# A change to a kernel

A Trainium2 kernel in Tile. Each change is traced through the code before it is run; then its result is given, and at the end why.

## The inputs

From the reference program:

~~~python
D_MODEL = 1024
BATCH = 1
SEQ = 256
DEPTH = 1
CHUNK = 64
Q_BLOCK = 128
EPS = 1e-6
D_FF = 2816
N_MOD = 9
MLA_HEADS = 8
MLA_Q_RANK = 768
MLA_KV_RANK = 256
MLA_NOPE = 128
MLA_ROPE = 64
MLA_V = 128
ROPE_THETA = 10000.0
GDN_HEADS = 8
GDN_DK = 128
GDN_DV = 128
CONV_W = 4
N_BRANCH = 2
IN_SPLITS = (MLA_Q_RANK, MLA_KV_RANK, MLA_ROPE, GDN_HEADS * GDN_DK, GDN_HEADS * GDN_DK, GDN_HEADS * GDN_DV, GDN_HEADS, GDN_HEADS, GDN_HEADS * GDN_DV, N_BRANCH * D_MODEL)
D_IN = sum(IN_SPLITS)
DEPTH_2 = 2
PLE_DIM = 256
SC_WIDTH = D_MODEL
SC_KERNEL = 3
SSM_INNER = 2 * D_MODEL
SSM_HEADDIM = 64
SSM_HEADS = SSM_INNER // SSM_HEADDIM
SSM_GROUPS = 4
SSM_STATE = 128
SSM_CONV = 4
SSM_CHUNK = 128
SSM_CONV_DIM = SSM_INNER + 2 * SSM_GROUPS * SSM_STATE
PROJ_SIZES = (SC_WIDTH, SC_WIDTH, SC_WIDTH,
              SSM_INNER, SSM_CONV_DIM, SSM_HEADS,
              D_MODEL, D_MODEL)
PROJ_DIM = sum(PROJ_SIZES)
PROJ_SPLITS = tuple(int(v) for v in np.cumsum(PROJ_SIZES)[:-1])
def setup_inputs(seed=0):
    out = dict(first_inputs(seed))
    for name, value in second_inputs(seed + 1).items():
        if name != "x":
            out[name + "_2"] = value
    return out
def setup_inputs(seed=0):
    import zlib
    import numpy as np
    out = dict(_drawn_inputs(seed))
    spreads = {}
    factors = {'b_ada': 4.859,
     'g_ffn1': 5.027,
     'g_mix': 4.327,
     'g_q_lat': 8.0,
     'g_kv_lat': 8.0,
     'a_log': 3.646,
     'g_gdn_out': 6.224,
     'g_ffn2': 4.767,
     'm_conv_b_2': 3.576,
     'm_D_2': 2.981,
     'ple_norm_2': 5.355}
    for name, (base, spread) in spreads.items():
        noise = np.random.default_rng([zlib.crc32(name.encode()), seed]).standard_normal(out[name].shape)
        drawn = base * np.exp(spread * noise) if base else spread * noise
        out[name] = __import__('jax').numpy.asarray(drawn.astype(out[name].dtype))
    for name, factor in factors.items():
        out[name] = (out[name] * factor).astype(out[name].dtype)
    return out
~~~

## The kernel

This version passes the check below. Parts that the changes do not touch are left out, as marked.

~~~python
from collections import deque
from contextlib import ExitStack
import numpy as np
import concourse.bass as bass
import concourse.tile as tile
from concourse import mybir
F32 = mybir.dt.float32
F32R = mybir.dt.float32r
AF = mybir.ActivationFunctionType
ALU = mybir.AluOpType
AX = mybir.AxisListType
D = 1024
S = 256
KD = D // 128
# ... lines 15 to 21 left out
    def __init__(self, name, src, layer, k0, kc, cols, ada=None):
        self.name, self.src, self.layer, self.k0, self.kc, self.cols = name, src, layer, k0, kc, cols
# ... lines 24 to 26 left out
def ffn_gate_up(name, wg, wu, layer, between):
    out = []
    for c in range(KF):
        cols = np.arange(c * 128, c * 128 + 128)
# ... lines 31 to 34 left out
def ffn_down(name, wd, layer):
    out = []
    for c in range(KD):
        cols = np.arange(c * 128, c * 128 + 128)
# ... lines 39 to 41 left out
def dense(name, src, layer, kc, cols):
    out = []
    for c in range(len(cols) // 128):
        for k0 in range(0, kc, 8):
            out.append(Unit(name, src, layer, k0, min(8, kc - k0), cols[c * 128:c * 128 + 128]))
    return out
# ... lines 48 to 63 left out
class Net:
# ... lines 65 to 67 left out
        self.S, self.V, self.T = (Engine(self, e, k) for e, k in ((nc.scalar, "act"), (nc.vector, "dve"), (nc.tensor, "pe")))
        self.G = nc.gpsimd
        self.t = {"act": 0.0, "dve": 0.0, "pe": 0.0}
        self.when = {}
# ... lines 72 to 77 left out
        self.tmp = pool("tmp", 2)
        self.one = pool("one", 1)
        self.pm = pool("pm", 4, space=bass.MemoryType.PSUM)
        self.pb = pool("pb", 4, space=bass.MemoryType.PSUM)
# ... lines 82 to 95 left out
        self.left = [g[2] for g in self.groups]
# ... lines 97 to 100 left out
        self.half = {}
        self.late = []
        self.bg = []
        self.width = 1
        self.ada_acc = {}
    def clock(self, key, name, a, k):
# ... lines 107 to 111 left out
        if key == "pe":
            one = name == "transpose" or (a[2] if len(a) > 2 else k["rhs"]).dtype == F32R
# ... lines 114 to 125 left out
    def col(self, key, i=0, p=128):
        c = self.par_at[key] + i
        return self.par[0:p, c:c + 1]
    def mul2(self, out, a, b):
        self.V.tensor_tensor(out=out, in0=a, in1=b, op=ALU.mult)
    def add2(self, out, a, b):
        self.V.tensor_tensor(out=out, in0=a, in1=b, op=ALU.add)
    def stt(self, out, a, s, b, op0=ALU.mult, op1=ALU.add):
        self.V.scalar_tensor_tensor(out=out, in0=a, scalar=s, in1=b, op0=op0, op1=op1)
    def act_(self, out, in_, f, **kw):
        self.S.activation(out, in_, f, **kw)
    def split(self, h, l, x):
        self.act_(h, x, AF.Copy)
        self.V.tensor_tensor(out=l, in0=x, in1=h, op=ALU.subtract)
    def split_g(self, h, l, x, g):
        self.act_(h, x, AF.Copy, scale=g)
        self.stt(l, x, g, h, ALU.mult, ALU.subtract)
    def load(self):
        while self.n_dma < len(self.groups) and (self.n_dma < RB or self.left[self.n_dma - RB] == 0):
            off, size, _ = self.groups[self.n_dma]
# ... lines 146 to 165 left out
    def lo(self):
# ... lines 167 to 178 left out
        self.left[g] -= 1
        if self.left[g] == 0:
# ... lines 181 to 201 left out
    def ahead(self, least=1):
        for _ in range(least):
            self.step()
        while self.can_hi():
            self.step()
    def take(self, name, n=1):
        out = []
        for r in range(self.pos, self.pos + n):
            i = self.order[r]
            assert self.plan[i].name == name, (self.plan[i].name, name)
            self.upto(i)
            self.t["pe"] = max(self.t["pe"], self.done_at.pop(i, 0) + 200)
            out.append((i, self.plan[i], *self.ready[i]))
        return out
    def release(self, units):
        for i, *_ in units:
            del self.ready[i]
        self.pos += len(units)
        self.ahead(len(units))
    def pump(self, force=False):
        for g in self.bg[:self.width]:
            if force or self.t["pe"] >= self.when.get(g, 0):
                if next(g, StopIteration) is StopIteration:
                    self.bg.remove(g)
# ... lines 226 to 231 stand in the diff
    def defer(self, gen):
        while len(self.late) >= 3:
            for _ in self.late.pop(0):
                pass
        self.late.append(gen)
    def evolve(self):
        for g in list(self.late):
            if next(g, StopIteration) is StopIteration:
                self.late.remove(g)
    def flush(self):
        while self.late:
            self.evolve()
    def mm3(self, ps, wh, wl, x, start, stop):
        xh, xl = x
        self.T.matmul(ps, wh, xh, start=start, stop=False, skip_group_check=True)
        self.T.matmul(ps, wh, xl, start=False, stop=False, skip_group_check=True)
        self.T.matmul(ps, wl, xh, start=False, stop=stop, skip_group_check=True)
    def blocks(self, units, j=0):
        out, k = [], 0
        for _, u, h, l in units:
            for i in range(u.kc):
                out.append((h[:, i, j * 128:j * 128 + 128], l[:, i, j * 128:j * 128 + 128]))
        return out
    def products(self, jobs, mov, late=False):
        K = len(mov)
        split = K - 1 if late else K
        for a, b in ((0, split), (split, K)):
            for ps, blk, first in jobs:
                for k in range(a, b):
                    self.mm3(ps, *blk[k], mov[k], start=(k == 0 and first), stop=(k == K - 1))
                    if k % 2 and not late:
                        self.pump()
    def dense(self, name, n, mov, evac, late=0, per=1):
        c, K = 0, len(mov)
        while c < n:
            if c < late:
                units = self.take(name, 2)
                pss = [self.pm.tile([128, 512], F32, tag="mm", name="mm")[:, 0:S] for _ in range(2)]
                self.products([(pss[i], self.blocks(units[i:i + 1]), True) for i in range(2)], mov, late=True)
                self.pump()
                for i in range(2):
                    self.defer(evac(c + i, pss[i]))
                self.release(units)
                c += 2
                continue
            ps = self.pm.tile([128, 512], F32, tag="mm", name="mm")[:, 0:S]
            k = 0
            for i in range(per):
                units = self.take(name, 1)
                blk = self.blocks(units)
                for j, w in enumerate(blk):
                    self.mm3(ps, *w, mov[k], start=k == 0, stop=k == K - 1)
                    k += 1
                    if j % 2:
                        self.pump()
                self.pump()
                if i == per - 1:
                    self.defer(evac(c, ps))
                self.release(units)
            c += 1
    def init_state(self):
        a = self.act
        self.x = a.tile([128, KD, S], F32, tag="x", name="x")
        self.xh = a.tile([128, KD, S], F32R, tag="xh", name="xh")
        self.xl = a.tile([128, KD, S], F32R, tag="xl", name="xl")
        self.mov = [(self.xh[:, k], self.xl[:, k]) for k in range(KD)]
        self.ones = self.const.tile([128, 128], F32, name="ones")
        self.eps = self.const.tile([128, 1], F32, name="eps")
# ... lines 300 to 305 left out
    def square_in(self, c, x):
        if c == 0:
            self.acc = self.tmp.tile([128, S], F32, tag="acc", name="acc")
            self.act_(self.acc, x, AF.Square)
        else:
            sq = self.tmp.tile([128, S], F32, tag="sq", name="sq")
# ... lines 312 to 314 left out
    def rstd(self, dim, tag="R", bias=None):
        ps = self.pb.tile([128, 512], F32, tag="bg", name="rs")
        self.T.matmul(ps[:, 0:S], self.ones, self.acc, start=True, stop=True)
        r = self.tmp.tile([128, S], F32, tag="rt", bufs=1, name="rt")
        self.act_(r, ps[:, 0:S], AF.Sqrt, scale=1.0 / dim, bias=self.eps[:, 0:1] if bias is None else bias)
        R = self.tmp.tile([128, S], F32, tag=tag, name=tag)
# ... lines 321 to 324 left out
            self.alt = self.act.tile([128, 16, S], F32R, tag="E", name="alt")
# ... lines 326 to 328 left out
        self.act_(h, x, AF.Copy, scale=self.col(g, c))
# ... lines 330 to 335 left out
        self.R = self.rstd(D)
        return
        yield
    def ffn(self, name, scale, then, R=None, fill=None):
        hh = [self.act.tile([128, 16, S], F32R, tag="A", name="hh"),
              self.act.tile([128, 12, S], F32R, tag="C", name="hm")]
        hl = self.act.tile([128, 16, S], F32R, tag="B", name="hl")
        H = [(hh[0][:, c], hl[:, c]) if c < 16 else (hh[1][:, c - 16], hh[1][:, c - 10]) for c in range(KF)]
        def evac(c, ps):
            if R is not None:
                t = self.tmp.tile([128, 2, S], F32, tag="gu4", name="gu")
# ... lines 347 to 350 left out
            sg = self.tmp.tile([128, S], F32, tag="sg", bufs=3, name="sg")
            self.act_(sg, t[:, 0], AF.Silu)
            yield
            hf = self.tmp.tile([128, S], F32, tag="hf", bufs=3, name="hf")
# ... lines 355 to 357 left out
            self.V.tensor_tensor(out=H[c][1], in0=hf, in1=H[c][0], op=ALU.subtract)
        for c in range(KF):
            u = self.take(name + "_gu", 2)
            ps = self.pm.tile([128, 2, S], F32, tag="mm", name="mm")
            self.products([(ps[:, j], self.blocks(u[j:j + 1]), j == 0) for j in range(2)], self.mov, late=c == 0)
# ... lines 363 to 365 left out
        def evac2(c, ps):
            s = scale if isinstance(scale, float) else scale[:, c:c + 1]
            self.stt(self.x[:, c], ps, s, self.x[:, c])
            yield
            yield from then(c)
        self.flush()
        st = None if fill is None else self.fill_begin(*fill)
        self.dense(name + "_d", KD, H, evac2, per=3)
        self.flush()
        if st is not None:
            self.fill(fill[0], st)
    def times_R(self, out, ps):
        self.mul2(out, ps, self.R)
    def taps(self, t, dst, w, n, m, j0, bias=None):
        a = self.tmp.tile([128, S], F32, tag="hf", bufs=3, name="cva")
        last = self.col(w, (n - 1) * m + j0)
        if bias is None:
            self.act_(a, t, AF.Copy, scale=last)
        else:
            self.act_(a, t, AF.Identity, scale=last, bias=bias)
        yield
        for i in range(n - 2, -1, -1):
            sh = n - 1 - i
            self.stt(a[:, sh:S], t[:, 0:S - sh], self.col(w, i * m + j0), a[:, sh:S])
        yield
        dst(a)
    def softplus_rows(self, out, x):
        T = lambda n: self.tmp.tile([128, S], F32, tag=n, bufs={"sg": 3, "hf": 3, "rt": 1}.get(n, 2), name="sp" + n)
        e, u, c, r = T("sg"), T("hf"), T("sq"), T("rt")
        self.act_(e, x, AF.Abs)
        yield
        self.act_(e, e, AF.Exp, scale=-1.0)
        yield
        self.V.tensor_scalar(u, e, 1.0, None, ALU.add)
        self.stt(c, u, -1.0, e, ALU.add, ALU.subtract)
        self.V.reciprocal(r, u)
        self.mul2(c, c, r)
        yield
        self.act_(u, u, AF.Ln)
        yield
        self.V.tensor_tensor(out=u, in0=u, in1=c, op=ALU.subtract)
        self.stt(out, x, 0.0, u, ALU.max, ALU.add)
# ... lines 408 to 429 stand in the diff
            V.tensor_scalar(t, t, self.col(n + "dtb"), None, ALU.add)
            yield
            dt = self.one.tile([128, S], F32, tag="dt", name="dt")
            na = self.one.tile([128, 1], F32, tag="na", name="na")
            self.act_(na, self.col(n + "al"), AF.Exp)
            yield from self.softplus_rows(dt, t)
            V.tensor_scalar(na, na, -1.0, None, ALU.mult)
            ac = self.one.tile([128, S], F32, tag="ac", name="ac")
            dl = self.tmp.tile([128, S], F32, tag="sq", name="dl")
            V.tensor_scalar(t, dt, na[:, 0:1], None, ALU.mult)
            for i in range(2):
                V.tensor_tensor_scan(ac[:, i * 128:i * 128 + 128], self.ones, t[:, i * 128:i * 128 + 128],
                                     initial=0.0, op0=ALU.mult, op1=ALU.add)
            V.tensor_scalar(dl[:, 0:128], ac[:, 0:128], ac[:, 127:128], None, ALU.subtract)
            hf = self.tmp.tile([128, S], F32R, tag="hf", bufs=3, name="hf")
# ... lines 445 to 609 stand in the diff
            self.mul2(t, bc[:, c], ps)
            yield
            self.add2(t, t, bc[:, 8 + c])
            self.act_(mg[:, c], t, AF.Copy)
            yield
            V.tensor_tensor(out=mg[:, 8 + c], in0=t, in1=mg[:, c], op=ALU.subtract)
        def evac_o(c, ps):
# ... lines 617 to 646 stand in the diff
        self.dense(n + "_o", 8, [(mg[:, k], mg[:, 8 + k]) for k in range(8)], evac_o, late=2)
        self.flush()
    def consts(self):
        c = self.aps["const"]
        self.ct = self.const.tile([128, 416], F32, name="ct")
        self.nc.gpsimd.dma_start(out=self.ct, in_=c[:, 0:416])
        self.ident = self.ct[:, 0:128]
        self.mle = self.ct[:, 128:256]
        self.mgt = self.ct[:, 288:416]
        self.sel = self.const.tile([128, 32], F32R, name="sel")
        self.act_(self.sel, self.ct[:, 256:288], AF.Copy)
    def table(self, a):
        t = self.one.tile([128, 896], F32, tag="k1", name="k1")
        self.nc.gpsimd.dma_start(out=t, in_=self.aps["const"][:, a:a + 896])
        return t
    def ada_piece(self, u, src):
        seg, part = u.ada
        if part == 0:
            self.ada_acc[seg] = self.tmp.tile([128, 1024], F32, tag="gu4", name="ada")
        acc = self.ada_acc[seg]
        for i in range(2):
            k = 2 * part + i
            w = src[:, i * 1024:i * 1024 + 1024]
            if k == 0:
                self.V.tensor_scalar(acc, w, self.cact[:, 0:1], None, ALU.mult)
            else:
                self.stt(acc, w, self.cact[:, k:k + 1], acc)
        if part == 3:
            self.bg.insert(0, self.ada_end(seg, self.ada_acc.pop(seg)))
    def ada_end(self, seg, acc):
        if seg > 1:
            yield
        ps = self.pb.tile([128, 512], F32, tag="bg", name="ada")
        for j in range(8):
            self.T.matmul(ps[:, j:j + 1], acc[:, j * 128:j * 128 + 128], self.ones[:, 0:1], start=True, stop=True)
        o = self.ada[:, seg * 8:seg * 8 + 8]
        b = self.par_at["b_ada"] + seg * 8
        self.add2(o, ps[:, 0:8], self.par[:, b:b + 8])
        kind = seg % 3
        if kind == 1:
            g = self.par_at[("g_ffn1", "g_mix", "g_ffn2")[seg // 3]]
            self.stt(o, o, 1.0, self.par[:, g:g + 8], ALU.add, ALU.mult)
        if seg in (2, 8):
            self.V.tensor_scalar(o, o, 0.5, None, ALU.mult)
    def adac(self, seg, c):
        return self.ada[:, seg * 8 + c:seg * 8 + c + 1]
    def x_scaled(self, seg, tag):
        def then(c):
            if c == 0:
                self.y = self.act.tile([128, KD, S], F32, tag=tag, name="y")
            self.act_(self.y[:, c], self.x[:, c], AF.Copy, scale=self.adac(seg, c))
# ... lines 698 to 709 left out
        h = self.tmp.tile([128, 4, S], F32R, tag="gu4", name="ph")
# ... lines 711 to 718 left out
            ps = [self.pm.tile([128, 512], F32, tag="mm", name="mm") for _ in range(2)]
# ... lines 720 to 729 left out
    def mixer1(self, then):
        V, T = self.V, self.T
        k1 = self.table(416)
        att, cos, sin = k1[:, 0:384], k1[:, 384:640], k1[:, 640:896]
        lat = self.act.tile([128, 16, S], F32R, tag="A", name="lat")
        qn = self.act.tile([128, 18, S], F32, tag="B", name="qn")
        kv = self.act.tile([128, 18, S], F32, tag="C", name="kv")
        ek = self.act.tile([128, 16, S], F32, tag="E", name="ek")
        om = self.act.tile([128, 16, S], F32R, tag="D", name="om")
# ... lines 739 to 741 left out
        sc = self.one.tile([128, 8, 8], F32, tag="cT", name="gsc")
        def evac_lat(o, n, g, tag):
            def f(c, ps):
                self.act_(lat[:, o + c], ps, AF.Copy, scale=self.col(g, c))
                self.stt(lat[:, 8 + o + c], ps, self.col(g, c), lat[:, o + c], ALU.mult, ALU.subtract)
                yield from self.square_in(c, ps)
                if c == n - 1:
                    yield
                    self.bg.insert(0, late(n, tag))
            return f
        def late(n, tag):
            acc = self.acc
            setattr(self, tag, self.rstd(n * 128, tag="R"))
            if tag == "Rk":
                ps = self.pb.tile([128, 512], F32, tag="bg", name="rkt")
# ... lines 757 to 763 left out
            t = self.tmp.tile([128, S], F32, tag="hf", bufs=3, name="rp")
# ... lines 765 to 767 left out
            t = self.tmp.tile([128, S], F32, tag="hf", bufs=3, name="rp")
# ... lines 769 to 772 left out
            t = self.tmp.tile([128, S], F32, tag="sg", bufs=3, name="pe")
# ... lines 774 to 778 left out
                o = [self.tmp.tile([128, S], F32, tag="sq", name="ko") for _ in range(2)]
# ... lines 780 to 785 left out
            x = self.tmp.tile([128, S], F32, tag="acc", name="ab")
# ... lines 787 to 789 left out
            be = self.tmp.tile([128, S], F32, tag="cm", bufs=1, name="be")
# ... lines 791 to 796 left out
        def columns():
            ps = self.pb.tile([128, 512], F32, tag="bg", name="gcol")
            for i in range(2):
                T.transpose(ps[:, i * 128:i * 128 + 128], gb[:, i * 128:i * 128 + 128], self.ident)
            for i in range(2):
                V.tensor_copy(sc[:, i], ps[:, i * 128:i * 128 + 8])
                V.tensor_copy(sc[:, 2 + i], ps[:, i * 128 + 32:i * 128 + 40])
            yield
            yield
            ps = self.pb.tile([128, 512], F32, tag="bg", name="gdec")
            T.matmul(ps[:, 0:16], self.mle, sc[:, 0:2].rearrange("p a b -> p (a b)"), start=True, stop=True)
            T.matmul(ps[:, 16:24], self.mgt, sc[:, 0], start=True, stop=True)
            self.act_(sc[:, 4:7].rearrange("p a b -> p (a b)"), ps[:, 0:24], AF.Exp)
            yield
            V.tensor_scalar(sc[:, 7], sc[:, 5], -1.0, None, ALU.mult)
# ... lines 812 to 816 left out
            t = self.tmp.tile([128, S], F32, tag="sg", bufs=3, name="uq")
# ... lines 818 to 826 left out
        def attend(i):
            hs = (2 * i, 2 * i + 1)
            scale = 192.0 ** -0.5
            pss = []
            for h in hs:
                ps = self.pb.tile([128, 512], F32, tag="bg", name="sc")
# ... lines 833 to 840 left out
            p = self.tmp.tile([128, 1024], F32, tag="gu4", name="p")
# ... lines 842 to 864 left out
                ps = self.pb.tile([128, 512], F32, tag="bg", name="pt")
# ... lines 866 to 870 left out
            ps = self.pb.tile([128, 512], F32, tag="bg", name="o")
# ... lines 872 to 887 left out
        for j in range(2):
            u = self.take("m1_uv", 1)
            _, _, h, l = u[0]
            for t in range(2):
                ps = self.pm.tile([128, 512], F32, tag="mm", name="mm")
                q = slice(t * 128, t * 128 + 128)
                for k in range(2):
                    xh, xl = lat[:, 6 + k, q], lat[:, 14 + k, q]
# ... lines 896 to 903 left out
        self.drain()
        gt = self.act.tile([128, 16, S], F32, tag="A", name="gt")
        def evac_gate(o):
            def f(c, ps):
                self.act_(gt[:, o + c], ps, AF.Sigmoid)
                yield
            return f
        self.width = 2
# ... lines 912 to 916 left out
        self.drain()
# ... lines 918 to 920 left out
        yg = self.act.tile([128, 16, S], F32R, tag="E", name="yg")
# ... lines 922 to 924 left out
        I = lambda t, i: t[:, i * 128:i * 128 + 128]
        def evac_head(h):
            P, o = gs[(h // 2) % 2], (h % 2) * 256
            def f(c, ps):
                if c < 3:
                    dst = P[:, c, o:o + 256]
                    yield from self.taps(ps, lambda a: self.act_(dst, a, AF.Silu), "w_conv", 4, 24, (8, 16, 0)[c] + h)
                else:
                    self.act_(P[:, 8, o:o + 256], ps, AF.Silu)
                    zd[h] = True
                    yield
                if c == 2 and h % 2:
                    yield
                    self.bg.append(gdn(h // 2))
            return f
        def gdn(gi):
            P = gs[gi % 2]
            kf, vf, qf, kt, nv, w5, w6, w7, z = (P[:, i] for i in range(9))
            scr = self.tmp.tile([128, 1024], F32, tag="gu4", name="scr")
# ... lines 944 to 947 left out
            bank = lambda nm: self.pb.tile([128, 512], F32, tag="bg", name=nm)
# ... lines 949 to 1014 left out
            st = bank("st")
# ... lines 1016 to 1038 left out
            mm = lambda o, a, b, first, last: T.matmul(o, a, b, start=first, stop=last, skip_group_check=True)
# ... lines 1040 to 1074 left out
            t = self.tmp.tile([128, S], F32, tag="sg", bufs=3, name="mg")
# ... lines 1076 to 1093 left out
        self.drain()
        self.width = 1
        mg = self.act.tile([128, 16, S], F32R, tag="D", name="mg")
        self.dense("m1_og", 8, [(yg[:, k], yg[:, 8 + k]) for k in range(8)], evac_og)
        self.flush()
        st = self.fill_begin(1, "A")
# ... lines 1100 to 1108 left out
                ps = self.pm.tile([128, 512], F32, tag="mm", name="mm")[:, 0:S]
# ... lines 1110 to 1115 left out
    def ple(self, l, then):
        n = "p%d" % l
        pp = self.act.tile([128, 8, S], F32, tag="D", name="pp")
        self.nc.gpsimd.dma_start(out=pp.rearrange("p a b -> p (a b)"), in_=self.pp[l])
        def evac_g(c, ps):
            t = self.tmp.tile([128, S], F32, tag="sg", bufs=3, name="pg")
            self.times_R(t, ps)
            yield
            self.act_(t, t, AF.Sigmoid)
            yield
            self.mul2(t, t, pp[:, c])
            self.add2(self.x[:, c], self.x[:, c], t)
            yield from then(c)
        self.dense(n + "_g", 8, [(self.alt[:, k], self.alt[:, 8 + k]) for k in range(8)], evac_g, late=2)
        self.flush()
    def x_first(self, g):
        ga, gf = self.par_at[g], self.par_at["g_final"]
        def then(c):
# ... lines 1134 to 1143 left out
            if c == 0:
                self.acc = self.tmp.tile([128, S], F32, tag="acc", name="acc")
                self.acc2 = self.tmp.tile([128, S], F32, tag="acc", name="acc2")
# ... lines 1147 to 1149 left out
            else:
                sq = self.tmp.tile([128, S], F32, tag="sq", name="sq")
# ... lines 1152 to 1167 left out
    def x_last(self, c):
        if c == 0:
            self.y = self.act.tile([128, KD, S], F32, tag="A", name="y")
        yield from self.square_in(c, self.x[:, c])
        self.act_(self.y[:, c], self.x[:, c], AF.Copy, scale=self.col("final_norm_2", c))
    def finish(self, out):
        R = self.rstd(D)
        for c in range(KD):
            self.mul2(self.y[:, c], self.y[:, c], R)
            self.nc.sync.dma_start(out=out[:, c], in_=self.y[:, c])
    def start(self):
        nc = self.nc
        self.c = self.one.tile([128, 8], F32, name="c")
# ... lines 1181 to 1186 left out
        self.act_(self.cact, self.c, AF.Silu)
        for c in range(KD):
            self.defer(self.square_in(c, self.x[:, c]))
        self.flush()
        self.R = self.rstd(D)
        self.upto(3)
        self.drain()
        y = self.y = self.act.tile([128, KD, S], F32, tag="D", name="y")
        for c in range(KD):
            self.act_(y[:, c], self.x[:, c], AF.Copy, scale=self.adac(1, c))
            self.G.tensor_tensor(out=y[:, c], in0=y[:, c], in1=self.R, op=ALU.mult)
        self.upto(7)
        self.drain()
        for c in range(KD):
            self.shifted(c, 0)
        self.ahead()
        self.consts()
def const_table():
    f = np.float32
    i = np.arange(128)
    a, b = i[:, None], i[None, :]
    sel = np.zeros((128, 32), f)
    sel[np.arange(64), np.arange(64) % 32] = 1.0
    parts = [np.eye(128, dtype=f), (a <= b).astype(f), sel, (a > b).astype(f)]
    q, k = np.arange(256)[:, None] // 64, np.arange(256)[None, :] // 64
    m = np.where(k <= q, 0.0, -1e30).astype(f)
    pos = np.arange(S, dtype=f)
    inv = (f(10000.0) ** (-np.arange(0, 64, 2, dtype=f) / f(64))).astype(f)
    ang = (pos[None, :] * inv[:, None]).astype(f)
    parts += [m[0:128, 0:128], m[128:256], np.tile(np.cos(ang), (4, 1)).astype(f), np.tile(np.sin(ang), (4, 1)).astype(f)]
    for s in (1, 2, 4, 8, 16, 32, 64):
        parts.append(((a // (2 * s) == b // (2 * s)) & (a % (2 * s) < s) & (b % (2 * s) >= s)).astype(f))
    return np.ascontiguousarray(np.concatenate(parts, 1))
def mixer2_plan(l):
    n = "m%d" % l
# ... lines 1222 to 1230 stand in the diff
    return [Unit("ada", "w_ada", 0, 2 * p, 2, np.arange(g * 1024, g * 1024 + 1024), ada=(g, p)) for g in segs for p in range(4)]
def wide(name, src, layer, kc, cols):
    return [Unit(name, src, layer, 0, kc, cols[a:a + 512]) for a in range(0, len(cols), 512)]
def mix(units, extra, every=1, start=0):
    out, extra = [], list(extra)
    for i, u in enumerate(units):
        out.append(u)
        if i >= start and (i - start) % every == 0 and extra:
            out.append(extra.pop(0))
    return out + extra
def mixer1_plan():
    r = np.arange
    W = lambda nm, cols: dense("m1" + nm, "w_in", 0, KD, cols)
    o = np.cumsum([0, 768, 256, 64, 1024, 1024, 1024, 8, 8, 1024, 2048])
    pe = r(o[2], o[3])
    ab = np.tile(np.concatenate([np.tile(r(o[6], o[7]), 4), np.tile(r(o[7], o[8]), 4)]), 2)
    out = W("_kv", r(o[1], o[2])) + W("_pe", np.concatenate([np.tile(pe[:32], 4), np.tile(pe[32:], 4)])) + W("_ab", ab)
    out += W("_ql", r(0, 768))
    h = r(8)[:, None]
    out += wide("m1_uk", "w_ukv", 0, 2, (h * 256 + r(128)).ravel())
    out += wide("m1_uv", "w_ukv", 0, 2, (h * 256 + 128 + r(128)).ravel())
    rope = lambda a, e: ((a + r(4)[:, None]) * 192 + 128 + 32 * e + r(32)).ravel()
    out += dense("m1_uq", "w_uq", 0, 6, np.concatenate([(h * 192 + r(128)).ravel(), rope(0, 0), rope(0, 1), rope(4, 0), rope(4, 1)]))
    out = mix(out, ada_units([5, 7, 6]), 2, 1)
    out += W("_gm", r(o[9], o[9] + 1024))
    hd = lambda h, which: np.concatenate([r(o[i] + h * 128, o[i] + h * 128 + 128) for i in which])
    for a, b in ((0, 4), (4, 8)):
        for which in ((4, 5, 3), (8,)):
            for h in range(a, b):
                out += W("_h", hd(h, which))
        if a == 0:
            out += W("_gg", r(o[9] + 1024, o[10]))
    out += dense("m1_om", "w_o_mla", 0, 8, r(1024))
    out += dense("m1_og", "w_o_gdn", 0, 8, r(1024)) + dense("m1_o", "w_out", 0, 8, r(1024))
    return out
def ple_plan(l):
    r = np.arange(1024)
    return dense("p%d_g" % l, "ple_w_gate_2", l, 8, r)
def full_plan():
    none = lambda c: []
    early = ada_units([2, 3, 4])
    last = ada_units([8])
    proj = lambda l: wide("p%d_p" % l, "ple_w_proj_2", l, 2, np.arange(1024))
# ... lines 1274 to 1277 left out
    out += ffn_gate_up("f2", "w2_gate", "w2_up", 0, lambda c: last[c // 4 - 1:c // 4] if c % 4 == 0 and 4 <= c < 20 else [])
# ... lines 1279 to 1286 left out
def full_par():
# ... lines 1288 to 1294 left out
    taps = lambda v: np.concatenate([feat(t) for t in v], 1)
# ... lines 1296 to 1324 left out
    return np.concatenate([np.concatenate(g, 1).ravel() for g in rows])
def pack_par(par, W):
    cols = []
# ... lines 1328 to 1330 left out
    return np.ascontiguousarray(np.concatenate(cols, 1).astype(np.float32, copy=False))
def network(ctx, tc, plan, par, aps):
# ... lines 1333 to 1341 left out
    for l in range(2):
        late = lambda k, l=l: lambda c: m.x_late(c, k + str(l))
# ... lines 1344 to 1348 left out
def kernel(**inputs):
    import concourse.bacc as bacc
    from concourse.bass_utils import run_bass_kernel_spmd
    W = {k: np.asarray(v) for k, v in inputs.items()}
# ... lines 1353 to 1370 left out
~~~

## The check

Each version is built for the chip and then run in the instruction-level simulator with its race detector on. The run must end, and the outputs must be finite and agree with the reference within bounds. A version can fail by a data race, a semaphore race, a deadlock, NaN or inf, wrong values, a read of memory that it has not written, or a refusal by the build. The simulator fills memory that was never written with NaN and refuses most reads of bytes that still belong to an earlier tile. Tile gives a tile its slot at its first write; tiles of one tag take their slots in the order in which the code first writes them, while other ready work may be reordered; a deadlock over slots is found when the kernel is built.

## Change 1, to the kernel above

~~~diff
--- before.py
+++ after.py
@@ -226,6 +226,9 @@
                     self.when.pop(g, None)
                 else:
                     self.when[g] = max(self.t["act"], self.t["dve"]) + 200
+    def spawn(self, g):
+        self.bg.append(g)
+        self.when[g] = max(self.t["act"], self.t["dve"]) + 200
     def drain(self):
         while self.bg:
             self.pump(True)
@@ -408,22 +411,29 @@
     def mixer2(self, l, then):
         n = "m%d" % l
         nc, V, T = self.nc, self.V, self.T
+        nm = self.act.tile([128, 16, S], F32R, tag="D", name="nm")
+        bc = self.act.tile([128, 16, S], F32, tag="E", name="bc")
         xs = self.act.tile([128, 16, S], F32, tag="A", name="xs")
         zz = self.act.tile([128, 16, S], F32, tag="B", name="zz")
-        tc_ = self.act.tile([128, 8, 512], F32, tag="C", name="ssd")
-        sc = self.act.tile([128, 16, S], F32R, tag="D", name="sc")
-        bc = self.act.tile([128, 16, S], F32, tag="E", name="bc")
-        cT = self.one.tile([128, 5, 32], F32, tag="cT", name="cT")
+        kb = self.act.tile([128, 8, 512], F32, tag="C", name="ssd")
+        cT = self.one.tile([128, 6, 32], F32, tag="cT", name="cT")
         st = self.one.tile([128, S], F32R, tag="st", name="st")
-        def conv(c, t, dst, j):
-            yield
-            yield from self.taps(t, lambda a: self.act_(dst, a, AF.Silu), n + "cw", 4, 24, j, self.col(n + "cb", j))
-        def evac_x(dst, j0):
-            def f(c, ps):
-                t = self.tmp.tile([128, S], F32, tag="sg", bufs=3, name="cvt")
-                self.times_R(t, ps)
-                yield from conv(c, t, dst[:, c], j0 + c)
-            return f
+        mov = [(nm[:, k], nm[:, 8 + k]) for k in range(KD)]
+        sc = lambda k: (self.xh[:, k], self.xl[:, k])
+        def normed():
+            for c in range(KD):
+                y = self.tmp.tile([128, S], F32, tag="hf", bufs=3, name="y")
+                g = self.col("mix_norm_2%d" % l, c)
+                self.mul2(y, self.x[:, c], self.R)
+                self.act_(nm[:, c], y, AF.Copy, scale=g)
+                yield
+                self.stt(nm[:, 8 + c], y, g, nm[:, c], ALU.mult, ALU.subtract)
+        def evac_ga(c, ps):
+            self.times_R(bc[:, 8 + c], ps)
+            yield
+            self.act_(bc[:, 8 + c], bc[:, 8 + c], AF.Sigmoid)
+            if c == 1:
+                yield from normed()
         def evac_dt(c, ps):
             t = self.tmp.tile([128, S], F32, tag="acc", name="dt")
             self.times_R(t, ps)
@@ -445,165 +455,158 @@
             V.tensor_copy(hf, ac)
             V.tensor_copy(st, ac)
             V.tensor_tensor(out=st[32:64], in0=ac[32:64], in1=hf[32:64], op=ALU.subtract)
-            self.bg.append(columns(dt, ac, dl))
+            self.spawn(columns(dt, ac, dl))
         def columns(dt, ac, dl):
             ps = self.pb.tile([128, 512], F32, tag="bg", name="cols")
             for i, t in enumerate((ac[:, 0:128], ac[:, 128:256], dt[:, 0:128], dt[:, 128:256], dl[:, 0:128])):
                 T.transpose(ps[:, i * 32:i * 32 + 32], t[0:32], self.ident[0:32, 0:32])
-            yield
-            self.act_(cT, ps[:, 0:160].rearrange("p (a b) -> p a b", b=32), AF.Copy)
-            yield
-            self.act_(cT[:, 4], cT[:, 4], AF.Exp, scale=-1.0)
             ea = self.one.tile([128, 32], F32, tag="ea", name="ea")
-            self.act_(ea, cT[:, 1], AF.Exp)
-            self.ea = ea
-        def group(g):
+            self.act_(cT[:, 2:5], ps[:, 64:160].rearrange("p (a b) -> p a b", b=32), AF.Copy)
+            self.act_(cT[:, 0:2], ps[:, 0:64].rearrange("p (a b) -> p a b", b=32), AF.Copy, scale=-1.0)
+            self.act_(cT[:, 4], ps[:, 128:160], AF.Exp, scale=-1.0)
+            self.act_(cT[:, 5], ps[:, 32:64], AF.Exp)
+            return
+            yield
+        def evac_conv(dst, j0):
+            return lambda c, ps: self.taps(ps, lambda a: self.act_(dst[:, c], a, AF.Silu), n + "cw", 4, 24, j0 + c, self.col(n + "cb", j0 + c))
+        k = lambda i: kb[:, i]
+        hv = lambda t: t.rearrange("p (h e) -> p h e", e=64)
+        I = lambda t, i: t[:, i * 128:i * 128 + 128]
+        def head(g, X, Y):
             Bg, Cg = bc[:, g], bc[:, 4 + g]
-            k = lambda i: tc_[:, i]
-            hv = lambda t: t.rearrange("p (h e) -> p h e", e=64)
-            bcast = lambda t: t[:, g * 8:g * 8 + 8, None].to_broadcast([128, 8, 64])
-            cb = self.pb.tile([128, 512], F32, tag="bg", name="cb")
+            col = lambda i: cT[:, i, g * 8:g * 8 + 8, None].to_broadcast([128, 8, 64])
             for i in range(2):
-                w = slice(i * 128, i * 128 + 128)
-                T.matmul(cb[:, w], Bg[:, w], Cg[:, w], start=True, stop=True)
-            T.transpose(cb[:, 256:384], Bg[:, 0:128], self.ident)
-            xp = []
+                for j in range(4):
+                    T.transpose(I(X[i], j), xs[:, 4 * g + j, i * 128:i * 128 + 128], self.ident)
+            yield
             for i in range(2):
-                p = self.pb.tile([128, 512], F32, tag="bg", name="xp")
-                for j in range(4):
-                    T.transpose(p[:, j * 128:j * 128 + 128], xs[:, 4 * g + j, i * 128:i * 128 + 128], self.ident)
-                xp.append(p)
+                T.matmul(I(Y[0], i), I(Bg, i), I(Cg, i), start=True, stop=True)
+            T.transpose(I(Y[0], 2), I(Bg, 0), self.ident)
+            for i in range(2):
+                self.mul2(hv(k(i)), hv(X[i]), col(2 + i))
             yield
             cm = self.tmp.tile([128, 2, 128], F32, tag="cm", bufs=1, name="cm")
-            self.mul2(cm, cb[:, 0:256].rearrange("p (a b) -> p a b", b=128),
+            self.mul2(cm, Y[0][:, 0:256].rearrange("p (a b) -> p a b", b=128),
                       self.mle[:, None, :].to_broadcast([128, 2, 128]))
-            bt = self.tmp.tile([128, 128], F32, tag="bt", name="bt")
-            self.act_(bt, cb[:, 256:384], AF.Copy)
-            self.mul2(hv(k(0)), hv(xp[0]), bcast(cT[:, 2]))
-            yield
-            self.mul2(hv(k(1)), hv(xp[1]), bcast(cT[:, 3]))
-            yield
-            yd = [self.pb.tile([128, 512], F32, tag="bg", name="yd") for _ in range(2)]
-            for half in range(2):
-                bp = [self.pb.tile([128, 512], F32, tag="bg", name="bp") for _ in range(2)]
-                for j in range(4):
-                    h = 8 * g + 4 * half + j
-                    T.matmul(bp[j // 2][:, (j % 2) * 256:(j % 2) * 256 + 256],
-                             self.sel[:, h:h + 1].to_broadcast([128, 128]), st, start=True, stop=True)
-                yield
-                yield
+            bt = self.bt = self.tmp.tile([128, 128], F32, tag="bt", name="bt")
+            self.act_(bt, I(Y[0], 2), AF.Copy)
+            def decay(q):
+                p = Y[1 - q % 2]
+                for j in range(2):
+                    h = 8 * g + 2 * q + j
+                    T.matmul(p[:, j * S:j * S + S], self.sel[:, h:h + 1].to_broadcast([128, 128]), st, start=True, stop=True)
+                for j in range(2):
+                    for i in range(2):
+                        h = 8 * g + 2 * q + j
+                        self.act_(I(k(2 + q), 2 * j + i), I(p, 2 * j + i), AF.Exp, bias=cT[:, i, h:h + 1])
+            def masked(q):
+                m = k(2 + q).rearrange("p (h f) -> p h f", f=S)
+                c = cm.rearrange("p a b -> p (a b)")[:, None, :].to_broadcast([128, 2, S])
+                self.stt(m, m, 1.0, c, ALU.min, ALU.mult)
+            def diag(q):
+                for j in range(2):
+                    for i in range(2):
+                        o = (2 * q + j) * 64
+                        T.matmul(X[i][:, o:o + 64], I(k(2 + q), 2 * j + i), k(i)[:, o:o + 64], start=True, stop=True)
+            decay(0)
+            yield
+            masked(0)
+            decay(1)
+            yield
+            diag(0)
+            masked(1)
+            decay(2)
+            yield
+            diag(1)
+            masked(2)
+            decay(3)
+            yield
+            diag(2)
+            masked(3)
+            self.mul2(hv(k(6)), hv(k(0)), col(4))
+            yield
+            diag(3)
+            self.act_(k(7), X[0], AF.Copy)
+            T.matmul(Y[1], bt, k(6), start=True, stop=True)
+            self.act_(k(2), Y[1], AF.Copy)
+            yield
+            T.matmul(Y[0], I(Cg, 1), k(2), start=True, stop=True)
+            self.mul2(hv(k(3)), hv(Y[0]), col(5))
+            self.add2(k(3), k(3), X[1])
+            yield
+        def tail(g, X):
+            for j in range(4):
                 for i in range(2):
-                    for j in range(4):
-                        h = 8 * g + 4 * half + j
-                        V.tensor_scalar(k(2 + 2 * half + i)[:, j * 128:j * 128 + 128],
-                                        bp[j // 2][:, (j % 2) * 256 + i * 128:(j % 2) * 256 + i * 128 + 128],
-                                        cT[:, i, h:h + 1], 0.0, ALU.subtract, ALU.min)
-                    self.act_(k(2 + 2 * half + i), k(2 + 2 * half + i), AF.Exp)
+                    T.transpose(I(X[j // 2], (j % 2) * 2 + i), I(k((7, 3)[i]), j), self.ident)
+            yield
+            for j in range(4):
+                c = 4 * g + j
+                self.stt(xs[:, c], xs[:, c], self.col(n + "D", c), X[j // 2][:, (j % 2) * S:(j % 2) * S + S])
+            self.spawn(post(g))
+        def ssd():
+            b = [self.pb.tile([128, 512], F32, tag="bg", name="ssd") for _ in range(4)]
+            last = iter(())
+            for g in range(4):
+                X, Y = (b[0:2], b[2:4]) if g % 2 == 0 else (b[2:4], b[0:2])
+                h = head(g, X, Y)
+                for _ in h:
+                    next(last, None)
                     yield
-                for i in range(2):
-                    m = k(2 + 2 * half + i).rearrange("p (h e) -> p h e", e=128)
-                    self.mul2(m, m, cm[:, i:i + 1, :].to_broadcast([128, 4, 128]))
-                yield
-                yield
-                for i in range(2):
-                    for j in range(4):
-                        o = (4 * half + j) * 64
-                        T.matmul(yd[i][:, o:o + 64], k(2 + 2 * half + i)[:, j * 128:j * 128 + 128],
-                                 k(i)[:, o:o + 64], start=True, stop=True)
-            yield
-            self.mul2(hv(k(6)), hv(k(0)), bcast(cT[:, 4]))
-            self.act_(k(7), yd[0], AF.Copy)
-            yield
-            sp = self.pb.tile([128, 512], F32, tag="bg", name="sp")
-            T.matmul(sp, bt, k(6), start=True, stop=True)
-            yt = self.pb.tile([128, 512], F32, tag="bg", name="yt")
-            for j in range(4):
-                T.transpose(yt[:, j * 128:j * 128 + 128], k(7)[:, j * 128:j * 128 + 128], self.ident)
-            yield
-            self.act_(k(2), sp, AF.Copy)
-            def out(yt, i):
-                for j in range(4):
-                    c = 4 * g + j
-                    w = xs[:, c, i * 128:i * 128 + 128]
-                    self.stt(w, w, self.col(n + "D", c), yt[:, j * 128:j * 128 + 128])
-            out(yt, 0)
-            yield
-            op = self.pb.tile([128, 512], F32, tag="bg", name="op")
-            T.matmul(op, Cg[:, 128:256], k(2), start=True, stop=True)
-            yield
-            self.mul2(hv(k(3)), hv(op), bcast(self.ea))
-            self.add2(k(3), k(3), yd[1])
-            yield
-            yt = self.pb.tile([128, 512], F32, tag="bg", name="yt")
-            for j in range(4):
-                T.transpose(yt[:, j * 128:j * 128 + 128], k(3)[:, j * 128:j * 128 + 128], self.ident)
-            yield
-            out(yt, 1)
-            yield
+                last = tail(g, X)
+                next(last)
+            for _ in last:
+                yield
+        def post(g):
+            w = slice(4 * g, 4 * g + 4)
+            self.act_(zz[:, w], zz[:, w], AF.Silu)
+            yield
+            self.mul2(zz[:, w], zz[:, w], xs[:, w])
+            sq = self.tmp.tile([128, 4, S], F32, tag="gu4", name="sq4")
+            self.act_(sq, zz[:, w], AF.Square)
+            yield
+            self.add2(sq[:, 0:2], sq[:, 0:2], sq[:, 2:4])
+            self.add2(sq[:, 0], sq[:, 0], sq[:, 1])
+            yield
+            ps = self.pm.tile([128, 512], F32, tag="mm", name="rs")
+            T.matmul(ps[:, 0:S], self.ones, sq[:, 0], start=True, stop=True)
+            self.act_(sq[:, 1], ps[:, 0:S], AF.Sqrt, scale=1.0 / 512, bias=self.eps[:, 0:1])
+            V.reciprocal(sq[:, 2], sq[:, 1])
+            yield
+            self.mul2(zz[:, w], zz[:, w], sq[:, 2:3].to_broadcast([128, 4, S]))
+            self.posted += 1
+        def post_split(g):
+            for c in range(4 * g, 4 * g + 4):
+                self.act_(yh[:, c], zz[:, c], AF.Copy, scale=self.col(n + "mn", c))
+                yield
+                self.stt(yl[:, c], zz[:, c], self.col(n + "mn", c), yh[:, c], ALU.mult, ALU.subtract)
         def evac_z(c, ps):
-            self.times_R(zz[:, c], ps)
+            self.act_(zz[:, c], ps, AF.Copy)
             yield
         def evac_cxb(c, ps):
             i = c // 3
             if c % 3 == 0:
-                t = self.cx = self.tmp.tile([128, S], F32, tag="acc", name="cx")
-                self.times_R(t, ps)
+                self.cx = self.tmp.tile([128, S], F32, tag="acc", name="cx")
+                self.act_(self.cx, ps, AF.Copy)
                 yield
             elif c % 3 == 1:
                 t = self.cx
                 self.mul2(t, t, ps)
-                self.times_R(t, t)
                 yield
                 def put(a):
                     self.cv = a
                 yield from self.taps(t, put, n + "sw", 3, 8, i)
             else:
                 t = self.tmp.tile([128, S], F32, tag="sg", bufs=3, name="sb")
-                self.times_R(t, ps)
-                yield
-                self.mul2(t, t, self.cv)
-                yield
-                self.act_(sc[:, i], t, AF.Copy)
-                yield
-                V.tensor_tensor(out=sc[:, 8 + i], in0=t, in1=sc[:, i], op=ALU.subtract)
-        def evac_g(o):
-            def f(c, ps):
-                self.times_R(bc[:, o + c], ps)
-                yield
-                self.act_(bc[:, o + c], bc[:, o + c], AF.Sigmoid)
-            return f
-        def post(g):
-            w = slice(4 * g, 4 * g + 4)
-            self.act_(zz[:, w], zz[:, w], AF.Silu)
-            yield
-            self.mul2(zz[:, w], zz[:, w], xs[:, w])
-            yield
-            acc = self.tmp.tile([128, S], F32, tag="acc", name="acc2")
-            sq = self.tmp.tile([128, 4, S], F32, tag="gu4", name="sq4")
-            self.act_(sq, zz[:, w], AF.Square)
-            yield
-            self.add2(sq[:, 0:2], sq[:, 0:2], sq[:, 2:4])
-            self.add2(acc, sq[:, 0], sq[:, 1])
-            yield
-            yield
-            ps = self.pb.tile([128, 512], F32, tag="bg", name="rs")
-            T.matmul(ps[:, 0:S], self.ones, acc, start=True, stop=True)
-            yield
-            r = self.tmp.tile([128, S], F32, tag="rt", bufs=1, name="rt")
-            self.act_(r, ps[:, 0:S], AF.Sqrt, scale=1.0 / 512, bias=self.eps[:, 0:1])
-            yield
-            V.reciprocal(acc, r)
-            yield
-            for c in range(4 * g, 4 * g + 4):
-                self.mul2(zz[:, c], zz[:, c], acc)
-                yield
-        def post_split(g):
-            for c in range(4 * g, 4 * g + 4):
-                self.act_(yh[:, c], zz[:, c], AF.Copy, scale=self.col(n + "mn", c))
-                yield
-                self.stt(yl[:, c], zz[:, c], self.col(n + "mn", c), yh[:, c], ALU.mult, ALU.subtract)
+                self.mul2(t, self.cv, ps)
+                yield
+                self.act_(sc(i)[0], t, AF.Copy)
+                yield
+                V.tensor_tensor(out=sc(i)[1], in0=t, in1=sc(i)[0], op=ALU.subtract)
         def evac_so(c, ps):
             self.mul2(bc[:, 8 + c], bc[:, 8 + c], ps)
+            yield
+        def evac_gm(c, ps):
+            self.act_(bc[:, c], ps, AF.Sigmoid)
             yield
         def evac_mo(c, ps):
             t = self.tmp.tile([128, S], F32, tag="sg", bufs=3, name="mg")
@@ -617,30 +620,31 @@
             self.add2(self.x[:, c], self.x[:, c], ps)
             yield
             yield from then(c)
-        self.dense(n + "_bc", 8, self.mov, evac_x(bc, 16), late=2)
+        self.dense(n + "_ga", 8, self.mov, evac_ga, late=2)
         self.dense(n + "_dt", 1, self.mov, evac_dt)
-        self.dense(n + "_xz", 32, self.mov, lambda c, ps: (evac_z if c % 2 else evac_x(xs, 0))(c // 2, ps))
+        self.dense(n + "_bc", 8, mov, evac_conv(bc, 16))
+        self.dense(n + "_x", 16, mov, evac_conv(xs, 0))
         self.flush()
+        self.drain()
+        self.posted = 0
+        self.width = 2
+        self.spawn(ssd())
+        self.dense(n + "_z", 16, mov, evac_z)
+        self.dense(n + "_cxb", 24, mov, evac_cxb)
+        self.flush()
+        print("left before so", len(self.bg))
+        self.dense(n + "_so", 8, [sc(k) for k in range(8)], evac_so)
+        print("left after so", len(self.bg))
+        self.drain()
+        yh = self.act.tile([128, 16, S], F32R, tag="A", name="yh")
+        yl = self.act.tile([128, 16, S], F32R, tag="C", name="yl")
         for g in range(4):
-            self.bg.append(group(g))
-        self.dense(n + "_cxb", 24, self.mov, evac_cxb)
-        self.dense(n + "_ga", 8, self.mov, evac_g(8))
+            self.spawn(post_split(g))
+        self.dense(n + "_gm", 8, mov, evac_gm)
         self.flush()
-        print("left after ga", len(self.bg))
-        self.drain()
-        for g in range(4):
-            self.bg.append(post(g))
-        self.width = 2
-        self.dense(n + "_gm", 8, self.mov, evac_g(0))
         print("left after gm", len(self.bg))
         self.drain()
         self.width = 1
-        yh = self.act.tile([128, 16, S], F32R, tag="A", name="yh")
-        yl = self.act.tile([128, 16, S], F32R, tag="C", name="yl")
-        for g in range(4):
-            self.bg.append(post_split(g))
-        self.dense(n + "_so", 8, [(sc[:, k], sc[:, 8 + k]) for k in range(8)], evac_so)
-        self.drain()
         mg = self.act.tile([128, 16, S], F32R, tag="D", name="mg")
         self.dense(n + "_mo", 8, [(yh[:, k], yl[:, k]) for k in range(16)], evac_mo, per=2)
         self.flush()
@@ -1222,9 +1226,10 @@
     r = lambda a, b: np.arange(a, b)
     W = lambda nm, cols: dense(n + nm, "w_in_2", l, KD, cols)
     cols = lambda starts, m: np.concatenate([r(a + i * 128, a + i * 128 + 128) for i in range(m) for a in starts])
-    out = W("_bc", r(7168, 8192)) + W("_dt", np.tile(r(8192, 8224), 4)) + W("_xz", cols((5120, 3072), 16))
-    out += W("_cxb", cols((1024, 2048, 0), 8)) + W("_ga", r(8224, 9248)) + W("_gm", r(9248, 10272))
-    out += dense(n + "_so", "sc_w_out_2", l, 8, r(0, 1024)) + dense(n + "_mo", "m_w_out_2", l, 16, r(0, 1024))
+    out = W("_ga", r(8224, 9248)) + W("_dt", np.tile(r(8192, 8224), 4)) + W("_bc", r(7168, 8192))
+    out += W("_x", r(5120, 7168)) + W("_z", r(3072, 5120)) + W("_cxb", cols((1024, 2048, 0), 8))
+    out += dense(n + "_so", "sc_w_out_2", l, 8, r(0, 1024)) + W("_gm", r(9248, 10272))
+    out += dense(n + "_mo", "m_w_out_2", l, 16, r(0, 1024))
     out += dense(n + "_o", "w_o_2", l, 8, r(0, 1024))
     return out
 def ada_units(segs):
~~~

### Trace

1. The diff by hunk.
- Hunk 1 adds `spawn`: it appends to `self.bg` and sets `self.when[g]`.
- Hunk 2 moves tag "D" to `nm` (F32R), renames `tc_` to `kb`, grows `cT` to [128,6,32], makes `sc(k)` alias `xh`/`xl`, adds `normed` and `evac_ga`.
- Hunk 3 rewrites `columns`, adds `evac_conv` reading PSUM, splits `group` into `head`/`tail`/`ssd` on four held "bg" tiles, moves `post` to a `pm` tile, drops `times_R` from the evacuations.
- Hunk 4 reorders the `dense` calls, spawns `ssd` before "_z", sets width 2.
- Hunk 5 reorders the plan.

2. Plan against calls. Calls: ga 8, dt 1, bc 8, x 16, z 16, cxb 24, so 8, gm 8, mo, o. The plan has the same order and column counts, with the old ranges (x 5120–7168, z 3072–5120). The `take` assert holds.

3. Is `nm` traced before "_bc" reads it? `normed` has 8 yields, inside `evac_ga(1)`. "_ga" uses late=2, so generators 0 and 1 are deferred together, then 2. `defer(evac(3))` finds three entries or fewer and pops at three: generator 0 at the latest by c=3, generator 1 by c=4 or 5, each run to its end. All 16 slices of `nm` are written within "_ga". `nm = x·R·g` replaces `R·(W·(g·x))`; that `self.mov` holds `g·x` under the key "mix_norm_2%d" lies in lines left out.

4. "hf" slots (bufs=3): each `y` is written, read twice and freed. `taps` tiles are held by at most three deferred generators, as `defer` enforces. The `hf` tile in `evac_dt` is written and read in one stretch. No cycle forms.

5. `taps` on PSUM. `self.act_(a, t, AF.Identity, ...)` reads PSUM on ScalarE; `self.stt(a[:, sh:S], t[:, 0:S - sh], col, a[:, sh:S])` has one PSUM tensor input, which is the limit the Trainium skill gives in "PSUM — Partial Sum Buffer". The two engines share a tile's bank and Tile serializes them. With `pm` at 4 slots, three late generators plus the current tile use exactly 4.

6. `columns`. It writes `cT[:,2:5]`, `cT[:,0:2] = -ac`, `cT[:,4] = exp(-dl)`, `cT[:,5] = exp(ac chunk 1)`, so all six slices exist. The leftover `ea` tile is never written and so never gets a slot; how the builder treats it is not printed. `flush()` then `drain()` trace `columns` before `ssd`.

7. The decay term. Old: `V.tensor_scalar(..., cT[:, i, h:h+1], 0.0, ALU.subtract, ALU.min)` then `AF.Exp`, so the exponent was at most 0. New: `self.act_(I(k(2+q), 2*j+i), I(p, 2*j+i), AF.Exp, bias=cT[:, i, h:h+1])`, with the clamp afterwards in `self.stt(m, m, 1.0, c, ALU.min, ALU.mult)`. Element [s,l] is exp(ac[l] − ac[s]). `ac` is a running sum of `dt·na` with `na = -exp(al)`, so it falls. For l < s the exponent is positive, up to the sum of dt·|A| over 127 steps. fp32 overflows past 88.7, which needs a mean dt·|A| of only 0.7. The projection enters `dt` through softplus, so values near 0.1–1 are plausible, and |A| of several units is usual for such heads; the draws of `al` and `dtb` are left out. Across 32 heads and two layers an overflow is likely. Then `k(2+q)` in SBUF holds +inf. `min(inf, 1) = 1`, times `cm`, which is zero there through `mle`, gives 0: the outputs recover, but inf has been written on the way.

8. Layout. `p` columns are j·256 + i·128, so `I(p, 2j+i)` is head j, chunk i. `masked` broadcasts `cm` as (i, l) over the two heads, which agrees. `diag` writes `X[i][:, o:o+64]` for o = 0…448 with lhsT [s,l] and rhs `k(i)`; each matmul has start=True, stop=True, so nothing accumulates. `X[i]` was last read by `mul2(hv(k(i)), ...)` earlier in the trace.

9. Bank use of Y. `cm` and `bt` read Y[0] before `decay(0)` writes Y[1] and `decay(1)` writes Y[0]. Each `decay` issues its exps at once. `T.matmul(Y[1], bt, k(6))` follows `decay(2)`'s reads; `k(2)` is overwritten after `diag(0)`, `k(3)` after `diag(1)`. Order holds.

10. `tail(g)` against `head(g+1)`, where Y(g+1) = X(g). `next(last)` traces the eight transposes of `k(7)` and `k(3)` into X(g). Segment 1 of the next head writes X(g+1) = Y(g), all read already, from `xs` slices of g+1. At its yield `next(last, None)` traces the four `stt` reads of X(g). Segment 2 is the first to write Y[0]. After g=3, `for _ in last` runs the `stt` lines. No value is lost.

11. Is `zz[:, w]` written before `post(g)`? A head has 9 yields, so `ssd` needs 10 pumps before `post(0)` spawns, 19, 28 and 37 for the later ones. Each "_z" column pumps 5 times, and more through time gating the generator only goes slower. Post 0 needs z0–z3: at the fastest rate, pump 10 falls in column 1 or 2, when z3 is not traced. The gate `self.t["pe"] >= self.when[g]` decides. A column costs 24 matmuls, about 2.6 µs; each head segment adds four 128-wide exps and a 512-wide `stt`, and fp32 matmuls add PE time too. `clock` is left out, so the pace cannot be fixed. A read of unwritten `zz` is possible; nothing in the printed lines guards it. `evac_z` writes at its first step, one `evolve` after its column.

12. `sc` over `xh`/`xl`. `self.mov` is last read by "_dt"; `evac_cxb` writes all eight pairs before `flush()` and "_so". `evac_cxb`: cx·ps gives C·x with R already in `nm`. "_gm" writes `bc[:, c]` after `drain()` ends `ssd`. `yh`/`yl` take tags A and C after `xs` and `kb` are finished, and `mg` takes D after "_gm".

13. Slots. `ssd` holds all four `pb` slots; `post` now uses `pm`, and no `rstd` or `ada_end` is printed in that span. `post`'s `ps` is a fifth possible "mm" tile, traced mid-column. Late generators in "_z"/"_cxb" read `ps` in their first step, so unless three are all unstarted a slot frees. Where `evolve` is called is left out; `defer` allows three pending plus the current tile, which would give a cycle only if all three were unstarted. "gu4" (bufs 2): at width 2, two posts at most.

14. Weighing. Step 7 does not depend on the schedule, only on the data, and occurs in `decay(0)` of the first head that overflows, before or near the first `post`. Step 11 (unwritten `zz`) is possible but hangs on timing; step 13 is weaker. The forecast is an inf from the unclamped `AF.Exp`, with a pass possible if the exponent stays under 88 or the clamp hides it.

Verdict before the run: it produces NaN or inf (chance of passing: 36 in 100).

### Result

The version produced NaN or inf.

~~~text
NonfiniteError: dt.float32@ssd_12797_set+256:[[512, 128], [1, 128]]_acted has 160 nonfinite elements, 0.9765625%
~~~

## Trying a fix

Step 7 found this fault. The message's pitch of 512 and offset of +256 with 128 columns fit `I(p, 2)` in `decay`, so j = 1, i = 0, acted on by `AF.Exp`; 160 of 16384 results overflow. The exponent must be held at 0 before the exponential, because `ALU.min` in `masked` comes too late.

~~~diff
--- before.py
+++ after.py
@@ -499,5 +499,6 @@
                     for i in range(2):
                         h = 8 * g + 2 * q + j
-                        self.act_(I(k(2 + q), 2 * j + i), I(p, 2 * j + i), AF.Exp, bias=cT[:, i, h:h + 1])
+                        V.tensor_scalar(I(k(2 + q), 2 * j + i), I(p, 2 * j + i), cT[:, i, h:h + 1], 0.0, ALU.add, ALU.min)
+                self.act_(k(2 + q), k(2 + q), AF.Exp)
             def masked(q):
                 m = k(2 + q).rearrange("p (h f) -> p h f", f=S)
~~~

`cT[:, 0:2]` already holds the negated sums, so `ALU.add` forms the exponent and `ALU.min` caps it at 0; every exponential is then at most 1, and `masked` stays valid. All four quarters of `k(2 + q)` are written before the exponential reads them. No tile is added. The remaining risk is step 11, `post` reading `zz` before its columns are traced, which the first fault may have hidden; the added instructions should delay `ssd` rather than advance it. Chance of passing: 77 in 100.

The patched version passed the check.

The run confirms that clamping before `AF.Exp` removes the nonfinite activation and that nothing else stopped the check; the patched version was not run on a chip. The pitch and offset in the message also fit `I(Y[0], 2)`, which `AF.Copy` reads for `bt`; the patch leaves that line as it was and the check passed, which leaves the exponential as the source. The patch cures the fault. It gives up part of the change: the bias is again added on VectorE by `V.tensor_scalar`, not inside the activation. `ALU.min` with 1.0 in `masked` is now redundant and could go. The run does not prove that `post` always follows its `zz` columns, only that it did in this build.

## Why change 1 failed

The deciding rule comes from the message: a nonfinite activation result stops the run, whatever clamps it later. Before the change, `ALU.subtract, ALU.min` with 0.0 stood in front of `AF.Exp` and held every exponent at or below 0, the masked-out elements included.

On a chip (not run) `ALU.min` with 1.0 would likely turn +inf into 1 and `mle` would zero it; what Exp returns there for large finite inputs, and how min treats inf, were not tested, so harm is unsettled.

The trace in hindsight. The trace's forecast was right, and step 7 decided it, though the size of dt·|A| was guessed because the draws are left out. Step 11's pump counts are right: the first pump stops at head 0's first yield; `spawn(post(0))` comes in the `next(last, None)` after head 1's first yield, pump 10, and each later head adds 9. Its "each head segment adds four 128-wide exps and a 512-wide `stt`" is too wide: of the nine segments only 3 to 6 hold the exps and only 4 to 7 the `stt`. Step 3's "generator 1 by c=4 or 5" does not follow from `defer` alone: if `evolve` runs in the left-out lines, the shorter generators can end first and the list need not reach three; the patched version's pass shows only that `nm` was written in time. Step 14 places the overflow in `decay(0)`, but each `decay(q)` handles two of a group's eight heads, so the first head that overflows can lie in any of the four calls; the message does not say which. Steps 3, 11 and 13 rested on left-out lines. The patched version keeps the unguarded `post`/`zz` order, the unwritten `ea` and the extra "mm" tile, and none of these failed in its build or its run.

To carry over. When a change moves a clamp or mask from before an `AF.Exp` to after it, bound the exponent over the masked-out elements too; a cumulative-sum difference there can exceed 88.7 and write inf.
